# Block-inverse level that joins 32-blocks into 64-blocks in the gated-delta recurrence: work split between the Vector and Scalar engines, with new semaphore counts

A Trainium2 kernel in raw Bass, reviewed for correctness before it was run.

## The reference

~~~python
import jax, jax.numpy as jnp
from jax import lax
import numpy as np
D_MODEL = 1024
BATCH = 1
SEQ = 2048
DEPTH = 1
CHUNK = 64
NORM_EPS = 1e-6
L2_EPS = 1e-6
CONV_WIDTH = D_MODEL // 2
CONV_K = 3
HGRN_HEADS = 4
HGRN_DK = 128
HGRN_DV = 128
HGRN_WIDTH = HGRN_HEADS * HGRN_DK
GDN_QK_HEADS = 4
GDN_V_HEADS = 8
GDN_DK = 128
GDN_DV = 128
GDN_CONV_K = 4
GDN_QK_WIDTH = GDN_QK_HEADS * GDN_DK
GDN_V_WIDTH = GDN_V_HEADS * GDN_DV
N_BRANCHES = 3
IN_SPLITS = (CONV_WIDTH, CONV_WIDTH, CONV_WIDTH, CONV_WIDTH,
             HGRN_WIDTH, HGRN_WIDTH, HGRN_HEADS * HGRN_DV, HGRN_HEADS * HGRN_DV,
             GDN_QK_WIDTH, GDN_QK_WIDTH, GDN_V_WIDTH, GDN_V_HEADS, GDN_V_HEADS, GDN_V_WIDTH,
             N_BRANCHES * D_MODEL)
IN_COLS = sum(IN_SPLITS)
MIN_F = 1e-30
kernel_name = "hybrid_conv_hgrn2_gdn_gated_merge"
def rmsnorm(x, w):
    xf = x.astype(jnp.float32)
    y = xf * lax.rsqrt(jnp.mean(xf * xf, axis=-1, keepdims=True) + NORM_EPS)
    return (y * w.astype(jnp.float32)).astype(x.dtype)
def head_rmsnorm(o, w):
    return o * lax.rsqrt(jnp.mean(o * o, axis=-1, keepdims=True) + NORM_EPS) * w.astype(jnp.float32)
def l2norm(x):
    return x * lax.rsqrt(jnp.sum(x * x, axis=-1, keepdims=True) + L2_EPS)
def masked_exp(diff, mask):
    return jnp.where(mask, jnp.exp(jnp.where(mask, diff, 0.0)), 0.0)
def causal_dwconv(x, w):
    k = w.shape[0]
    return lax.conv_general_dilated(
        x, w[:, None, :].astype(x.dtype), window_strides=(1,), padding=((k - 1, 0),),
        dimension_numbers=('NWC', 'WIO', 'NWC'), feature_group_count=x.shape[-1])
def to_chunks(x, heads):
    b, s, hd = x.shape
    return x.reshape(b, s // CHUNK, CHUNK, heads, hd // heads).transpose(0, 3, 1, 2, 4)
def scalar_chunks(x):
    b, s, h = x.shape
    return x.reshape(b, s // CHUNK, CHUNK, h).transpose(0, 3, 1, 2)
def from_chunks(o):
    b, h, n, l, d = o.shape
    return o.transpose(0, 2, 3, 1, 4).reshape(b, n * l, h, d)
def hgrn2_chunked(q, k, v, log_f):
    g = jnp.cumsum(log_f, axis=-2)
    g_last = g[..., -1:, :]
    q_inter = q * jnp.exp(g)
    k_state = k * jnp.exp(g_last - g)
    causal = jnp.tril(jnp.ones((CHUNK, CHUNK), dtype=bool))[:, :, None]
    mv = lambda a: jnp.moveaxis(a, 2, 0)
    def step(state, inp):
        qc, kc, vc, gc, qi, ks, gl = inp
        diff = gc[..., :, None, :] - gc[..., None, :, :]
        decay = masked_exp(diff, causal)
        scores = jnp.einsum('bhtk,bhtsk,bhsk->bhts', qc, decay, kc)
        o = jnp.einsum('bhts,bhsv->bhtv', scores, vc) + jnp.einsum('bhtk,bhkv->bhtv', qi, state)
        state = jnp.exp(gl)[..., 0, :, None] * state + jnp.einsum('bhsk,bhsv->bhkv', ks, vc)
        return state, o
    b, h = q.shape[0], q.shape[1]
    s0 = jnp.zeros((b, h, q.shape[-1], v.shape[-1]), jnp.float32)
    _, o = lax.scan(step, s0, (mv(q), mv(k), mv(v), mv(g), mv(q_inter), mv(k_state), mv(g_last)))
    return jnp.moveaxis(o, 0, 2)
def gated_delta_chunked(q, k, v, log_a, beta):
    g = jnp.cumsum(log_a, axis=-1)
    g_last = g[..., -1]
    diff = g[..., :, None] - g[..., None, :]
    strict = jnp.tril(jnp.ones((CHUNK, CHUNK), dtype=bool), -1)
    causal = jnp.tril(jnp.ones((CHUNK, CHUNK), dtype=bool))
    decay_strict = masked_exp(diff, strict)
    decay_causal = masked_exp(diff, causal)
    kb = k * beta[..., None]
    m = jnp.einsum('bhntk,bhnsk->bhnts', k, kb) * decay_strict
    eye = jnp.eye(CHUNK, dtype=jnp.float32)
    rhs = jnp.concatenate([v, k * jnp.exp(g)[..., None]], axis=-1)
    sol = lax.linalg.triangular_solve(eye + m, rhs, left_side=True, lower=True, unit_diagonal=True)
    u, w = sol[..., :v.shape[-1]], sol[..., v.shape[-1]:]
    a_qk = jnp.einsum('bhntk,bhnsk->bhnts', q, kb) * decay_causal
    q_inter = q * jnp.exp(g)[..., None]
    k_state = kb * jnp.exp(g_last[..., None] - g)[..., None]
    mv = lambda a: jnp.moveaxis(a, 2, 0)
    def step(state, inp):
        uc, wc, aqk, qi, ks, gl = inp
        e = uc - jnp.einsum('bhlk,bhkv->bhlv', wc, state)
        o = jnp.einsum('bhlk,bhkv->bhlv', qi, state) + jnp.einsum('bhts,bhsv->bhtv', aqk, e)
        state = jnp.exp(gl)[..., None, None] * state + jnp.einsum('bhlk,bhlv->bhkv', ks, e)
        return state, o
    b, h = q.shape[0], q.shape[1]
    s0 = jnp.zeros((b, h, q.shape[-1], v.shape[-1]), jnp.float32)
    _, o = lax.scan(step, s0, (mv(u), mv(w), mv(a_qk), mv(q_inter), mv(k_state), mv(g_last)))
    return jnp.moveaxis(o, 0, 2)
def setup_inputs(seed: int = 0) -> dict:
    key = jax.random.key(seed)
    ks = jax.random.split(key, 16)
    f32 = jnp.float32
    nrm = lambda k, shape, scale: jax.random.normal(k, shape, f32) * scale
    dt = jnp.exp(jax.random.uniform(ks[7], (DEPTH, GDN_V_HEADS), f32, np.log(1e-3), np.log(1e-1)))
    return {
        "x": nrm(ks[0], (BATCH, SEQ, D_MODEL), 1.0),
        "norm_w": 1.0 + nrm(ks[1], (DEPTH, D_MODEL), 0.02),
        "w_in": nrm(ks[2], (DEPTH, D_MODEL, IN_COLS), D_MODEL ** -0.5),
        "b_gate": nrm(ks[3], (DEPTH, N_BRANCHES * D_MODEL), 0.1),
        "conv_a": nrm(ks[4], (DEPTH, CONV_K, CONV_WIDTH), CONV_K ** -0.5),
        "conv_c": nrm(ks[5], (DEPTH, GDN_CONV_K, 2 * GDN_QK_WIDTH + GDN_V_WIDTH), GDN_CONV_K ** -0.5),
        "a_log": jnp.log(jax.random.uniform(ks[6], (DEPTH, GDN_V_HEADS), f32, 1.0, 16.0)),
        "dt_bias": dt + jnp.log(-jnp.expm1(-dt)),
        "lower_bounds": nrm(ks[8], (DEPTH, HGRN_WIDTH), 0.5),
        "hgrn_norm_w": 1.0 + nrm(ks[9], (DEPTH, HGRN_DV), 0.02),
        "gdn_norm_w": 1.0 + nrm(ks[10], (DEPTH, GDN_DV), 0.02),
        "w_out_a": nrm(ks[11], (DEPTH, CONV_WIDTH, D_MODEL), CONV_WIDTH ** -0.5),
        "w_out_b": nrm(ks[12], (DEPTH, HGRN_HEADS * HGRN_DV, D_MODEL), (HGRN_HEADS * HGRN_DV) ** -0.5),
        "w_out_c": nrm(ks[13], (DEPTH, GDN_V_WIDTH, D_MODEL), GDN_V_WIDTH ** -0.5),
        "w_o": nrm(ks[14], (DEPTH, D_MODEL, D_MODEL), D_MODEL ** -0.5),
        "final_norm_w": 1.0 + nrm(ks[15], (D_MODEL,), 0.02),
    }
def reference(x, norm_w, w_in, b_gate, conv_a, conv_c, a_log, dt_bias, lower_bounds,
              hgrn_norm_w, gdn_norm_w, w_out_a, w_out_b, w_out_c, w_o, final_norm_w):
    f32 = jnp.float32
    bsz, seq = x.shape[0], x.shape[1]
    split_idx = tuple(int(s) for s in np.cumsum(IN_SPLITS)[:-1])
    p = jax.nn.softmax(lower_bounds.astype(f32), axis=0)
    lbs = jnp.cumsum(p, axis=0) - p[0]
    for l in range(DEPTH):
        h = rmsnorm(x, norm_w[l])
        proj = jnp.einsum('bsd,dc->bsc', h, w_in[l])
        (a_b, a_c, a_x, a_z, b_q, b_f, b_i, b_z,
         c_q, c_k, c_v, c_beta, c_a, c_z, g_all) = jnp.split(proj, split_idx, axis=-1)
        gates = jax.nn.sigmoid(g_all + b_gate[l]).reshape(bsz, seq, N_BRANCHES, D_MODEL)
        y_a = a_b * causal_dwconv(a_c * a_x, conv_a[l]) * jax.nn.silu(a_z)
        y_a = jnp.einsum('bsc,cd->bsd', y_a, w_out_a[l])
        lb = lbs[l].reshape(1, HGRN_HEADS, 1, 1, HGRN_DK)
        qb = to_chunks(jax.nn.silu(b_q.astype(f32)) * HGRN_DK ** -0.5, HGRN_HEADS)
        fz = to_chunks(b_f.astype(f32), HGRN_HEADS)
        f_gate = lb + (1.0 - lb) * jax.nn.sigmoid(fz)
        log_f = jnp.log(jnp.maximum(f_gate, MIN_F))
        kb = 1.0 - f_gate
        vb = to_chunks(b_i.astype(f32), HGRN_HEADS)
        o_b = from_chunks(hgrn2_chunked(qb, kb, vb, log_f))
        y_b = head_rmsnorm(o_b, hgrn_norm_w[l]).reshape(bsz, seq, -1) * jax.nn.silu(b_z.astype(f32))
        y_b = jnp.einsum('bsc,cd->bsd', y_b.astype(x.dtype), w_out_b[l])
        qkv = jax.nn.silu(causal_dwconv(jnp.concatenate([c_q, c_k, c_v], axis=-1), conv_c[l])).astype(f32)
        qc, kc, vc = jnp.split(qkv, (GDN_QK_WIDTH, 2 * GDN_QK_WIDTH), axis=-1)
        rep = GDN_V_HEADS // GDN_QK_HEADS
        qc = jnp.repeat(l2norm(qc.reshape(bsz, seq, GDN_QK_HEADS, GDN_DK)), rep, axis=2) * GDN_DK ** -0.5
        kc = jnp.repeat(l2norm(kc.reshape(bsz, seq, GDN_QK_HEADS, GDN_DK)), rep, axis=2)
        beta = jax.nn.sigmoid(c_beta.astype(f32))
        log_a = -jnp.exp(a_log[l].astype(f32)) * jax.nn.softplus(c_a.astype(f32) + dt_bias[l].astype(f32))
        o_c = gated_delta_chunked(
            to_chunks(qc.reshape(bsz, seq, -1), GDN_V_HEADS), to_chunks(kc.reshape(bsz, seq, -1), GDN_V_HEADS),
            to_chunks(vc, GDN_V_HEADS), scalar_chunks(log_a), scalar_chunks(beta))
        y_c = head_rmsnorm(from_chunks(o_c), gdn_norm_w[l]).reshape(bsz, seq, -1) * jax.nn.silu(c_z.astype(f32))
        y_c = jnp.einsum('bsc,cd->bsd', y_c.astype(x.dtype), w_out_c[l])
        merged = gates[:, :, 0] * y_a + gates[:, :, 1] * y_b + gates[:, :, 2] * y_c
        x = x + jnp.einsum('bsd,de->bse', merged, w_o[l])
    return rmsnorm(x, final_norm_w)
_drawn_inputs = setup_inputs
def setup_inputs(seed=0):
    import zlib
    import numpy as np
    out = dict(_drawn_inputs(seed))
    spreads = {}
    factors = {'norm_w': 3.089,
     'b_gate': 3.016,
     'hgrn_norm_w': 8.0,
     'gdn_norm_w': 8.0,
     'final_norm_w': 2.861}
    for name, (base, spread) in spreads.items():
        noise = np.random.default_rng([zlib.crc32(name.encode()), seed]).standard_normal(out[name].shape)
        drawn = base * np.exp(spread * noise) if base else spread * noise
        out[name] = __import__('jax').numpy.asarray(drawn.astype(out[name].dtype))
    for name, factor in factors.items():
        out[name] = (out[name] * factor).astype(out[name].dtype)
    return out
~~~

## The kernel before

This version passed the check below.

Parts that the change does not touch are left out, as marked.

~~~python
from contextlib import ExitStack
import concourse.bass as bass
from concourse import mybir
F32 = mybir.dt.float32
F32R = mybir.dt.float32r
I32 = mybir.dt.int32
ALU = mybir.AluOpType
ACT = mybir.ActivationFunctionType
P = 128
LEVELS = P.bit_length() - 1
BLK = 512
EPS = 1e-6
MIN_F = 1e-30
F_SPLIT = 2.0 ** -60
NEG_HALF = -0.5
TABLES = "natural_log_exp_and_others"
SILU_TABLES = "silu_and_others"
SIGMOID_TABLES = "sigmoid_and_others"
class Dims:
    def __init__(self, x, w_in, w_out_a, w_out_b, w_out_c):
        self.seq, self.d = x.shape[1], x.shape[2]
        self.cols = w_in.shape[2]
# ... lines 23 to 107 left out
class Constants:
    def __init__(self, nc, dm, io, keep, c):
        self.nc, self.dm, self.io, self.keep, self.rows = nc, dm, io, keep, vector_rows(dm)
        self.vec = c.enter_context(nc.sbuf_tensor("vec", [P, P], F32))
        self.low = c.enter_context(nc.sbuf_tensor("low", [P, 4, dm.hh], F32))
        sem = lambda n: c.enter_context(nc.semaphore("c_" + n))
# ... lines 114 to 163 left out
def norm_and_transpose(nc, dm, io, keep, h_dram, front):
    rows = vector_rows(dm)
    K, V = dm.kt, dm.vh
    HK, T = K // 2, dm.win
    first = 2 * BLK // P
    per = BLK // P
    XIN, XN, HT, SETS = 4, 3, 2, 3
    bh, bl = front["h_high"], front["h_low"]
    assert T == 2 * first
    with ExitStack() as c:
        sb = lambda n, s, d=F32: c.enter_context(nc.sbuf_tensor(n, s, d))
# ... lines 175 to 181 left out
        ps = [c.enter_context(nc.psum_tensor(f"ps_h{i}", [P, BLK], F32)) for i in range(2 * SETS)]
        ps_s = [c.enter_context(nc.psum_tensor(f"ps_s{i}", [P, BLK], F32)) for i in range(2)]
        sem = lambda n: c.enter_context(nc.semaphore("n_" + n))
# ... lines 185 to 204 left out
        with nc.Block() as block:
# ... lines 206 to 237 left out
            def _(act):
# ... lines 239 to 260 left out
                def keep_small(g):
                    act.wait_ge(summed, per * (g + 1))
                    if g >= 2:
                        act.wait_ge(columns, g - 1)
                    fn(small[:, g % 2, :], ps_s[g % 2][0:2 * V, :], ACT.Copy).then_inc(kept, 1)
                nc.scalar.preload_act_table_set(TABLES)
                after = {4: [lambda: high(P1)], 5: [lambda: high(P2)], 6: [lambda: keep_small(0)], 8: [lambda: high(P3)],
# ... lines 268 to 276 left out
                act.wait_ge(w0_in, 32)
                fn(front["w0_high"][:], front["raw0"][:, 0, 0:HK, :], ACT.Copy).then_inc(w0_high, 1)
                keep_small(3)
            @block.tensor
# ... lines 281 to 389 left out
def project(nc, dm, io, keep, front, h_dram, s_dram, y_dram, g_dram):
# ... lines 391 to 393 left out
    SB, HK = dm.seq // (2 * BLK), K // 2
# ... lines 395 to 408 left out
    N = len(pairs)
# ... lines 410 to 433 left out
    RING = 4
# ... lines 435 to 449 left out
    with ExitStack() as c:
        sb_ = lambda n, s, d=F32: c.enter_context(nc.sbuf_tensor(n, s, d))
# ... lines 452 to 465 left out
        T, V = dm.win, dm.vh
        z = free_ap(t3[:], 0, [[T * V, 6], [1, T * V]])
        bank = lambda n: c.enter_context(nc.psum_tensor(n, [P, BLK], F32))
        X, Y, Z = ([bank(f"p_{n}{i}") for i in range(2)] for n in "xyz")
        own_sems = []
        def sem(n):
            own_sems.append(nc.alloc_semaphore("p_" + n))
# ... lines 473 to 529 left out
        with nc.Block() as block:
# ... lines 531 to 673 left out
            def _(act):
                fn = nc.scalar.activation
                def high_part(p, j):
# ... lines 677 to 680 left out
                    else:
                        act.wait_ge(s_made, 4 * p + {P5: 1, P7: 2, P6: 3, P3: 4}[j])
                    fn(wh(j), place(p, j), ACT.Copy).then_inc(high, 1)
                def token_high(sb, j):
                    of, _ = halves(j)
# ... lines 686 to 689 left out
                    else:
                        act.wait_ge(b_sum, len(sum_order) * (sb - 1) + sum_order.index(j) + 1)
                    fn(high_, exact, ACT.Copy).then_inc(b_high, 1)
                def squash(x, src):
                    wait_slot(act, x)
# ... lines 695 to 702 left out
                def from_x(q):
                    act.wait_ge(prod, product_no[q, P4])
                    if kind[q] == "conv":
                        wait_c_free(act, q, 1, 0)
                        fn(of_unit(q, 1, 0), X[q % 2][:], ACT.Copy).then_inc(x_act, 1)
                    elif kind[q] in ("silu", "gate"):
                        squash((q, 1, 0), X[q % 2][:])
                        pass_on(act, by_act, act_no[q, 1, 0], x_act)
                    elif kind[q] == "forget":
                        wait_slot(act, (q, "v", 0))
                        fn(slot((q, "v", 0)), X[q % 2][:], ACT.Copy).then_inc(by_act, 1)
                        pass_on(act, by_act, act_no[q, "v", 0], x_act)
                def exp_of(q, t):
# ... lines 716 to 774 left out
                for p in range(N):
                    q, more = before(p), p + 1 < N
                    act.wait_ge(prod, product_no[p, P1])
                    if p > 0:
                        act.wait_ge(c11, p)
                    fn(m1[:], X[p % 2][:], ACT.Copy).then_inc(m1_ready, 1)
                    if more:
                        high_part(p + 1, P1)
# ... lines 783 to 795 left out
                    if p >= 2:
                        act.wait_ge(c12, p - 1)
                    fn(u2[:, p % 2, :], X[p % 2][:], ACT.Copy).then_inc(u2_ready, 1)
                    if more:
                        high_part(p + 1, P6)
# ... lines 801 to 808 left out
                    if p > 0:
                        act.wait_ge(c22, p)
                    fn(u3[:], X[p % 2][:], ACT.Copy).then_inc(u3_ready, 1)
                    if not more:
                        act.wait_ge(keys_in, 16)
# ... lines 814 to 1093 left out
BASE = 4
SUB = 1 << BASE
def recur(nc, dm, io, keep, front, lead, s_dram, y_dram):
    tiles, H, Q, V = branch_tiles(dm), dm.hh, dm.qh, dm.vh
    assert H == 4 and Q == 4 and V == 8
    NH, NK, NZ = 5 * H, 2 * Q, 2 * V
    KH, QH, NG, VH, ZH = (tiles[k] for k in ("hk", "hq", "h_neg_g", "hv", "hz"))
    HOP = H * P
    last = P - 1
    win = dm.win
    NB = P // SUB
    pitch = P * P + P
    hw = keep["head_w"]
    ak_dram = nc.dram_tensor("an_scratch", [V * pitch], F32).ap()
    inv_dram = [nc.dram_tensor(f"inverse_scratch{i}", [V * pitch], F32).ap() for i in range(2)]
    with ExitStack() as c:
        sb = lambda n, s, d=F32: c.enter_context(nc.sbuf_tensor(n, s, d))
# ... lines 1111 to 1120 left out
        R, TT, W = sb("R", [P, V, P]), sb("T", [P, V, P]), sb("W", [P, V, P])
# ... lines 1122 to 1124 left out
        yc, yh = front["ring"][:].rearrange("p (u a) (b n) -> p u (a b) n", u=2, n=P), sb("yh", [P, 2, H, P])
        dx, hx, kql = sb("dx", [P, 2, HOP]), sb("hx", [P, 2, HOP]), sb("kql", [P, 2, HOP])
        hx_inv, pairs = sb("hx_inv", [P, HOP]), sb("pairs", [P, P])
        egh, qe, ke, A = sb("egh", [P, H, P]), sb("qe", [P, HOP]), sb("ke", [P, H, P]), sb("A", [P, H, P])
        vht, kht, sqh, SH = (sb(n, [P, H, P]) for n in ("vht", "kht", "sqh", "SH"))
        bank = lambda n: c.enter_context(nc.psum_tensor("b_" + n, [P, 4, P], F32))
        G, HB, M = [bank(f"g{i}") for i in range(2)], [bank(f"h{i}") for i in range(2)], [bank(f"m{i}") for i in range(4)]
        sems, per = {}, {}
        def count(**each):
            for n, k in each.items():
                sems[n], per[n] = c.enter_context(nc.semaphore("r_" + n)), k
        levels = LEVELS - BASE
        steps = 2 * (SUB - 2)
        count(m_ssq=2, m_ga=2, m_gb=2, m_kq=2, m_vt=2, m_ks=2, m_kt=1, m_hvt=1, m_w=2 * levels, m_z=2 * levels,
              m_hs=7, m_e=2, m_o=2, m_ds=2, m_hkt=1, m_ho=1, m_hds=1, m_hn=1, m_n=2)
        count(rn_ready=4, dec_ready=2, eg_ready=2, vt_ready=2, kt_ready=1, hv_ready=1, w_ready=2 * levels,
              h_exp=8, h_inv=1, e_h=1, e_ready=2, kht_ready=1, sqh_ready=1, sqc_ready=2, rnh_ready=2, rnc_ready=4, x_banked=1, x_ready=1, xt_ready=1)
        count(sq_ready=1, la_ready=2, db_ready=1, dm_ready=1, dx_ready=8, qg_ready=1, ks_ready=1, qe_ready=1, ke_ready=1)
        count(qkn_ready=2, ak_ready=2, aq_ready=2, x_set=1, x_step=steps, h_kq=8, h_pred=7, res=8, t_done=2, t_half=4, r_turned=6,
              r_done=2, t1c_ready=2, t1h_ready=1, y_h=1, y_c=2, s_done=8, hs_done=4)
        k_in, ak_out, x_in, x_out, xt_out, r_in, t_in = (c.enter_context(nc.semaphore("r_" + n)) for n in (
            "k_in", "ak_out", "x_in", "x_out", "xt_out", "r_in", "t_in"))
        h_in, z_in = ([c.enter_context(nc.semaphore(f"r_{n}{u}")) for u in range(2)] for n in ("h_in", "z_in"))
        yh_out, yc_out = lead["y_out"]
        lead_done, zeroed, zero_out, split, m_col, col_exp, cols, pairs_set = (c.enter_context(nc.semaphore("r_" + n)) for n in (
            "lead_done", "zeroed", "zero_out", "split", "m_col", "col_exp", "cols", "pairs_set"))
        def wait(engine, w, name, k):
            if w * per[name] + k > 0:
                engine.wait_ge(sems[name], w * per[name] + k)
        flat = lambda t: t[:].rearrange("p a b -> p (a b)")
        four = lambda t, g: t[:, 4 * g:4 * g + 4, :]
        ab = keep["ab"][:, 0:win * 2 * V].rearrange("p (w c) -> p w c", c=2 * V)
        exp_bank = {2: M[3], 3: M[1], 4: M[2], 5: M[3], 6: M[1]}
        growth = lambda l: flat(exp_bank[l]) if l in exp_bank else hx[:, l % 2, :]
        XP = lambda v: free_ap((M[0] if v > 0 else G[1])[0:V * NB, 0, :], 0, [[SUB, SUB], [1, SUB]])
        diagonal = lambda d: bass.AP(d.tensor, d.offset, [[SUB * P + SUB, V * NB], [P, SUB], [1, SUB]])
        whole = lambda d: bass.AP(d.tensor, d.offset, [[P, P], [pitch, V], [1, P]])
        with nc.Block() as block:
            @block.sync
            def _(sp):
                cut = lambda w: bass.ds(w * P, P)
                of_c = tiles["q"]
                def load_k(w):
                    wait(sp, w - 1, "qkn_ready", 2)
                    wait(sp, w - 1, "sq_ready", 1)
                    sp.dma_start(kin[:], s_dram[of_c:of_c + NK, :, cut(w)].rearrange("t p n -> p t n")).then_inc(k_in, 16)
# ... lines 1171 to 1182 left out
                def blocks_out(v):
                    wait(sp, v, "ak_ready", 2)
                    sp.dma_start(whole(ak_dram), ak[:, v % 2, :, :]).then_inc(ak_out, 16)
                    sp.wait_ge(ak_out, 16 * (v + 1))
                    wait(sp, v - 1, "x_step", steps)
                    sp.dma_start(X[:], diagonal(ak_dram)).then_inc(x_in, 16)
                def inverses_back(v):
# ... lines 1190 to 1199 left out
                    wait(sp, v - 1, "m_w", 2 * levels)
                    sp.dma_start(TT[:], whole(inv_dram[1])).then_inc(t_in, 16)
                    sp.wait_ge(x_out, 16 * (v + 1))
                    wait(sp, v - 1, "m_e", 2)
# ... lines 1204 to 1235 left out
            def _(pool):
# ... lines 1237 to 1254 left out
                def differences(w, l):
# ... lines 1256 to 1259 left out
                    if l < LEVELS:
# ... lines 1261 to 1263 left out
                        tt(free_ap(dx[:, l % 2, :], 0, halves), left, mid, ALU.subtract)
                        tt(free_ap(dx[:, l % 2, :], b, halves), mid, right, ALU.subtract).then_inc(sems["dx_ready"], 1)
                    else:
                        end = free_ap(hin[:, u, NG, :], last, [[P, H], [0, P]])
# ... lines 1268 to 1277 left out
                def state_operands(w):
# ... lines 1279 to 1282 left out
                    if w + 1 == win:
                        return
                    wait(pool, w, "h_exp", LEVELS + 1)
                    wait(pool, w - 1, "m_hkt", 1)
                    tt(flat(ke), hin[:, u, KH:KH + H, :].rearrange("p h n -> p (h n)"), hx[:, LEVELS % 2, :], ALU.mult).then_inc(sems["ke_ready"], 1)
                pool.wait_ge(split, 2)
                log_decays(0)
# ... lines 1290 to 1321 left out
            def _(pe):
# ... lines 1323 to 1327 left out
                def norms(v):
                    wait(pe, v, "sq_ready", 1)
                    wait(pe, v - 2, "s_done", 8)
                    if v == 1:
                        wait(pe, 0, "aq_ready", 2)
                    for g in range(2):
                        mm(M[g][:], keep["ones"][:], sq[:, g, :], start=True, stop=True).then_inc(sems["m_ssq"], 1)
# ... lines 1335 to 1338 left out
                def decays_between(v):
                    wait(pe, v, "la_ready", 2)
                    wait(pe, v, "rn_ready", 3)
                    for g in range(2):
                        wait(pe, v - 1, "res", 4 * g + 4)
                        sum_parts(M[g], later_r, g).then_inc(sems["m_gb"], 1)
                def decays_from_start(v):
# ... lines 1346 to 1350 left out
                def products_kq(v):
                    wait(pe, v, "qkn_ready", 2)
                    for g in range(2):
                        wait(pe, v, "dec_ready", g + 1)
# ... lines 1355 to 1387 left out
                def scores(w, l):
                    if l == 0:
                        wait(pe, w, "h_kq", 2)
                        wait(pe, w - 1, "sqh_ready", 1)
                        wait(pe, w - 1, "t1h_ready", 1)
                    else:
                        wait(pe, w, "h_kq", l + 2)
                        if l == 1:
                            wait(pe, w - 1, "y_h", 1)
                        else:
                            wait(pe, w, "h_pred", l - 1)
                    for h in range(H):
                        cut = slice(h * P, (h + 1) * P)
# ... lines 1401 to 1406 left out
                            blocks = lambda at: kql[:, l % 2, at + h * P // 2:at + (h + 1) * P // 2]
                            x = mm(HB[l % 2][0:P // 2, h, 0:P // 2], blocks(0), blocks(HOP // 2), start=True, stop=True)
                        else:
                            n = 1 << l
                            x = mm(HB[l % 2][:, h, 0:P // 2].rearrange("p (a b) -> p a b", b=n), a,
                                   free_ap(kql[:, l % 2, :], h * P + n, [[2 * n, P // (2 * n)], [1, n]]), start=True, stop=True)
                    x.then_inc(sems["m_hs"], 1)
                def level_w(w, l):
                    i = 2 * (l - BASE)
                    if i == 0:
                        pe.wait_ge(t_in, 16 * (w + 1))
                        wait(pe, w, "ak_ready", 2)
                    for g in range(2):
                        if i == 0:
                            wait(pe, w - 1, "y_c", g + 1)
                        elif l == 5:
                            wait(pe, w, "t_done", g + 1)
                        else:
                            wait(pe, w, "t_half", 2 * g + 2)
                            wait(pe, w, "r_turned", 2 * g + 4)
                        for h in range(4 * g, 4 * g + 4):
                            b = 1 << l
                            if l == LEVELS - 1:
                                x = mm(G[g][P // 2:P, h % 4, 0:P // 2], ak[:, w % 2, h, P // 2:P], TT[:, h, 0:P // 2], start=True, stop=True)
                                continue
                            x = mm(G[g][:, h % 4, 0:P // 2].rearrange("p (a b) -> p a b", b=b), ak[:, w % 2, h, :],
                                   free_ap(TT[:, h, :], 0, [[2 * b, P // (2 * b)], [1, b]]), start=True, stop=True)
                        x.then_inc(sems["m_w"], 1)
                def level_z(w, l):
                    i = 2 * (l - BASE)
                    if i == 0:
                        pe.wait_ge(r_in, 16 * (w + 1))
                    for g in range(2):
                        wait(pe, w, "w_ready", i + g + 1)
                        if l == 5:
                            wait(pe, w, "r_turned", g + 1)
                        for h in range(4 * g, 4 * g + 4):
                            if l == LEVELS - 1:
                                x = mm(G[g][0:P // 2, h % 4, 0:P // 2], W[P // 2:P, h, 0:P // 2], R[P // 2:P, h, P // 2:P], start=True, stop=True)
                            elif l == 5:
                                x = mm(G[g][0:P // 2, h % 4, 0:P // 2].rearrange("p (a b) -> p a b", b=32), W[:, h, 0:P // 2],
                                       free_ap(R[:, h, :], 32, [[64, 2], [1, 32]]), start=True, stop=True)
                            else:
                                x = mm(G[g][:, h % 4, 0:P // 2], R[:, h, :], W[:, h, 0:P // 2], start=True, stop=True)
                        x.then_inc(sems["m_z"], 1)
                def products_e(w):
                    for g in range(2):
                        wait(pe, w, "r_done", g + 1)
                        wait(pe, w, "res", 4 * g + 4)
                        for h in range(4 * g, 4 * g + 4):
                            x = mm(G[g][:, h % 4, :], R[:, h, :], r[:, h, :], start=True, stop=True)
                        x.then_inc(sems["m_e"], 1)
                def products_o(w, g):
                    wait(pe, w, "e_ready", g + 1)
                    if w + 1 < win:
                        wait(pe, w + 1, "eg_ready", g + 1)
                    else:
                        wait(pe, w, "hv_ready", 1)
                        wait(pe, w, "kt_ready", 1)
                    wait(pe, w, "h_kq", (6, 7)[g])
                    if g == 0:
                        wait(pe, w, "qg_ready", 1)
                        wait(pe, w, "aq_ready", 2)
                    for h in range(4 * g, 4 * g + 4):
                        mm(M[2 + g][:, h % 4, :], S[:, h, :], qg[:, h, :], start=True, stop=False)
                        x = mm(M[2 + g][:, h % 4, :], e[:, h, :], aq[:, w % 2, h, :], start=False, stop=True)
                    x.then_inc(sems["m_o"], 1)
                def products_ds(w, g):
                    if g == 1:
                        wait(pe, w, "ks_ready", 1)
                        wait(pe, w, "h_kq", 8)
                        wait(pe, w + 1, "aq_ready", 2)
                    else:
                        wait(pe, w + 1, "xt_ready", 1)
# ... lines 1481 to 1493 left out
                def products_ho(w):
                    wait(pe, w, "qe_ready", 1)
                    wait(pe, w, "hv_ready", 1)
                    wait(pe, w, "h_pred", 7)
                    wait(pe, w - 1, "hs_done", 4)
                    for h in range(H):
# ... lines 1500 to 1577 left out
            def _(act):
# ... lines 1579 to 1581 left out
                def key_norms(v):
                    wait(act, v - 1, "qkn_ready", 2)
                    for g in range(2):
                        wait(act, v, "m_ssq", g + 1)
# ... lines 1586 to 1588 left out
                def decays_between(v):
                    if v > 0:
                        wait(act, v - 1, "ak_ready", 2)
                        wait(act, v - 1, "aq_ready", 2)
                    for g in range(2):
                        wait(act, v, "m_gb", g + 1)
# ... lines 1595 to 1600 left out
                def level_exp(w, l):
                    wait(act, w, "dx_ready", l + 1)
                    more = w + 1 < win
                    if l == 0:
                        wait(act, w - 1, "h_kq", 2)
                        fn(hx_inv[:], dx[:, 0, :], ACT.Exp, scale=-1.0).then_inc(sems["h_inv"], 1)
                    elif l == 1:
                        wait(act, w - 1, "ke_ready", 1)
                    elif l == 2:
                        wait(act, w + 1, "eg_ready", 2) if more else wait(act, w, "kt_ready", 1)
                    elif l == 3:
                        wait(act, w + 1, "aq_ready", 2) if more else wait(act, w, "res", 8)
                    elif l == 4:
                        wait(act, w + 1, "eg_ready", 1) if more else wait(act, w, "hv_ready", 1)
                    else:
                        wait(act, w, "h_kq", {5: 4, 6: 5, 7: 3}[l])
                    fn(growth(l), dx[:, l % 2, :], ACT.Exp).then_inc(sems["h_exp"], 1)
                def copy_w(w, l):
                    for g in range(2):
                        wait(act, w, "m_w", 2 * (l - BASE) + g + 1)
                        rows = slice(P // 2 if l == LEVELS - 1 else 0, P)
                        fn(four(W, g)[rows, :, 0:P // 2], G[g][rows, :, 0:P // 2], ACT.Copy).then_inc(sems["w_ready"], 1)
                def copy_v(w):
                    for g in range(2):
                        wait(act, w, "m_vt", g + 1)
                        fn(four(vt, g), M[2 + g][:], ACT.Copy).then_inc(sems["vt_ready"], 1)
                def copy_k(w):
                    wait(act, w, "m_kt", 1)
                    fn(kt[:], M[3][:], ACT.Copy).then_inc(sems["kt_ready"], 1)
                def copy_hv(w):
                    wait(act, w, "m_hvt", 1)
                    fn(vht[:], M[2][:], ACT.Copy).then_inc(sems["hv_ready"], 1)
                def from_start_h(w):
                    wait(act, w - 1, "hs_done", 4)
                    act.wait_ge(h_in[w % 2], 16 * (w // 2) + 16)
                    fn(egh[:], hin[:, w % 2, NG:NG + H, :], ACT.Exp, scale=-1.0).then_inc(sems["e_h"], 1)
                def copy_e(w):
                    for g in range(2):
                        wait(act, w, "m_e", g + 1)
                        fn(four(e, g), G[g][:], ACT.Copy, scale=-1.0).then_inc(sems["e_ready"], 1)
                def square_c(w, g):
                    wait(act, w, "m_o", g + 1)
                    fn(four(sqc, g), M[2 + g][:], ACT.Square).then_inc(sems["sqc_ready"], 1)
                def blocks_in(v):
                    wait(act, v, "x_set", 1)
                    if v > 0:
                        wait(act, v, "aq_ready", 2)
                    fn(XP(v), X[:], ACT.Copy).then_inc(sems["x_banked"], 1)
                def inverses_out(v):
                    wait(act, v, "x_step", steps)
                    if v > 0:
                        act.wait_ge(x_out, 16 * v)
                        act.wait_ge(xt_out, 16 * v)
                    fn(XI[:], XP(v), ACT.Copy).then_inc(sems["x_ready"], 1)
                    fn(XT[:], free_ap(XP(v), 0, [[1, SUB], [SUB, SUB]]), ACT.Copy).then_inc(sems["xt_ready"], 1)
                def copy_hk(w):
                    wait(act, w, "m_hkt", 1)
                    fn(kht[:], G[1][:], ACT.Copy).then_inc(sems["kht_ready"], 1)
                def square_h(w):
                    wait(act, w, "m_ho", 1)
# ... lines 1661 to 1689 left out
                for w in range(win):
                    v = w + 1
                    if w > 0:
                        copy_v(w)
                        rstd_h(w - 1)
                    copy_w(w, 4)
                    if w > 0:
                        copy_k(w)
                    if 0 < w < win - 1:
                        decays_between(v)
                    if w > 0:
                        copy_hv(w)
                        level_exp(w, 1)
                        from_start_h(w)
                    if 0 < w < win - 1:
                        decays_from_start(v)
                    if w > 0:
                        level_exp(w, 2)
                    copy_w(w, 5)
                    level_exp(w, 3)
                    level_exp(w, 4)
                    copy_w(w, 6)
                    if v < win:
                        blocks_in(v)
                    level_exp(w, 5)
                    level_exp(w, 6)
                    if v < win:
                        level_exp(w, 7)
                    copy_e(w)
                    square_c(w, 0)
                    if v < win:
                        inverses_out(v)
                    square_c(w, 1)
                    if v < win:
                        copy_hk(w)
                    rstd_c(w, 0)
                    square_h(w)
                    rstd_c(w, 1)
                    if v + 1 < win:
# ... lines 1729 to 1733 left out
            def _(dve):
# ... lines 1735 to 1737 left out
                def keys(v):
# ... lines 1739 to 1744 left out
                    for g in range(2):
                        wait(dve, v, "rn_ready", 2 * g + 2)
                        tt(qkn[:, g, :].rearrange("p (h n) -> p h n", n=P), kin[:, Q * g:Q * g + Q, :],
                           rn[:, g, :].rearrange("p (h n) -> p h n", n=P), ALU.mult).then_inc(sems["qkn_ready"], 1)
                def product(g, part):
                    return free_ap(M[g][:, part, :], 0, [[2 * P, 2], [0, 2], [1, P]])
                two = lambda t, g: four(t, g).rearrange("p (a b) n -> p a b n", b=2)
                def an_keys(v):
# ... lines 1753 to 1756 left out
                    for g in range(2):
                        wait(dve, v, "m_kq", g + 1)
                        tt(two(ak[:, v % 2, :, :], g), product(g, 1), two(dec, g), ALU.mult).then_inc(sems["ak_ready"], 1)
                def an_queries(v):
                    wait(dve, v - 2, "m_o", 2)
                    for g in range(2):
                        tt(two(aq[:, v % 2, :, :], g), product(g, 0), two(dec, g), ALU.mult).then_inc(sems["aq_ready"], 1)
                def unit_diagonal(v):
                    dve.wait_ge(x_in, 16 * (v + 1))
                    nc.vector.memset(free_ap(X[:], 0, [[SUB + 1, SUB]]), 1.0).then_inc(sems["x_set"], 1)
                def substitute(v, rows):
                    for j in rows:
# ... lines 1769 to 1771 left out
                        else:
                            wait(dve, v, "x_step", at)
                        n = SUB - 1 - j
                        above = free_ap(XP(v), j + 1, [[SUB, j], [1, n]])
                        tt(part[:, 0:j, 0:n], free_ap(X[:], j, [[SUB, j], [0, n]]), free_ap(XP(v), j * SUB + j + 1, [[0, j], [1, n]]),
                           ALU.mult).then_inc(sems["x_step"], 1)
                        wait(dve, v, "x_step", at + 1)
                        tt(above, above, part[:, 0:j, 0:n], ALU.add).then_inc(sems["x_step"], 1)
                def residual(w):
                    wait(dve, w, "vt_ready", 2)
                    for h in range(V):
                        if h % 4 == 0:
                            wait(dve, w, "m_ks", h // 4 + 1)
                        stt(r[:, h, :], M[h // 4][:, h % 4, :], col[:, 0, w, h:h + 1], vt[:, h, :], ALU.mult, ALU.add).then_inc(sems["res"], 1)
                def pair_kq(w):
                    rows = lambda at: hin[:, w % 2, at:at + H, :].rearrange("p h n -> p (h n)")
                    dve.wait_ge(h_in[w % 2], 16 * (w // 2) + 16)
                    wait(dve, w - 1, "m_hs", 7)
                    wait(dve, w, "h_inv", 1)
                    tt(kql[:, 0, :], rows(KH), hx_inv[:], ALU.mult).then_inc(sems["h_kq"], 1)
                    wait(dve, w, "h_exp", 1)
                    tt(kql[:, 1, :], rows(QH), hx[:, 0, :], ALU.mult).then_inc(sems["h_kq"], 1)
                def pair_scores(w):
                    wait(dve, w - 1, "m_ho", 1)
                    wait(dve, w, "m_hs", 1)
                    tt(A[:], HB[0][:], free_ap(pairs[:], 0, [[0, H], [1, P]]), ALU.mult).then_inc(sems["h_pred"], 1)
                def level_kq(w, l):
                    b = 1 << l
# ... lines 1800 to 1803 left out
                    apart = lambda t: t.rearrange("p (a n b) -> p n a b", a=2, b=b)
                    tt((apart if l == LEVELS - 2 else shape)(kql[:, l % 2, :]), kq, shape(growth(l)), ALU.mult).then_inc(sems["h_kq"], 1)
                def level_pred(w, l):
                    wait(dve, w, "h_pred", l)
                    wait(dve, w, "m_hs", l + 1)
                    if l == LEVELS - 1:
                        nc.vector.tensor_copy(A[0:P // 2, :, P // 2:P], HB[l % 2][0:P // 2, :, 0:P // 2]).then_inc(sems["h_pred"], 1)
                    elif l == LEVELS - 2:
                        n = 1 << l
                        nc.vector.tensor_copy(A[0:n, :, n:2 * n], HB[l % 2][0:n, :, 0:n])
                        nc.vector.tensor_copy(A[2 * n:3 * n, :, 3 * n:P], HB[l % 2][n:2 * n, :, n:2 * n]).then_inc(sems["h_pred"], 1)
                    else:
                        n = 1 << l
                        blocks = lambda at, step, heads: free_ap(at, 0, [[heads, H], [step, P // (2 * n)], [1, n]])
                        pred(blocks(A[:, 0, n:P], 2 * n, P), blocks(masks["upper"][:, l, n:P], 2 * n, 0).bitcast(I32),
                             blocks(HB[l % 2][:, 0, :], n, P)).then_inc(sems["h_pred"], 1)
                def level_32(w):
                    for g in range(2):
                        wait(dve, w, "m_z", g + 1)
                        blocks = lambda at, step, heads: free_ap(at, 0, [[heads, 4], [step, P // (2 * SUB)], [1, SUB]])
                        pred(blocks(TT[:, 4 * g, :], 2 * SUB, P), blocks(masks["lower"][:, 0, :], 2 * SUB, 0).bitcast(I32),
                             blocks(G[g][:, 0, :], SUB, P)).then_inc(sems["t_done"], 1)
                        wait(dve, w, "t_done", g + 1)
                        nc.vector.transpose(four(R, g).rearrange("p h n -> p (h n)"), four(TT, g).rearrange("p h n -> p (h n)")
                                            ).then_inc(sems["r_turned"], 1)
                def level_64(w):
                    for g in range(2):
                        wait(dve, w, "m_z", 2 + g + 1)
                        for at in (0, 64):
                            left, right, packed = slice(at, at + 32), slice(at + 32, at + 64), slice(at // 2, at // 2 + 32)
                            nc.vector.tensor_copy(R[left, 4 * g:4 * g + 4, right], G[g][packed, :, packed]).then_inc(sems["r_turned"], 1)
                            nc.vector.transpose(TT[right, 4 * g:4 * g + 4, left], G[g][packed, :, packed]).then_inc(sems["t_half"], 1)
                def level_128(w):
                    for g in range(2):
                        wait(dve, w, "m_z", 4 + g + 1)
                        nc.vector.tensor_copy(R[0:P // 2, 4 * g:4 * g + 4, P // 2:P], G[g][0:P // 2, :, 0:P // 2]).then_inc(sems["r_done"], 1)
                def weigh_c(w):
                    u = w % 2
                    if w < 2:
                        for k in (2 * u, 2 * u + 1):
                            dve.wait_ge(front["out_done"][k], front["out_total"][k])
                    if w >= 2:
                        dve.wait_ge(yc_out[u], 16 * (w // 2))
                    for g in range(2):
                        wait(dve, w, "sqc_ready", g + 1)
                        stt(yc[:, u, 4 * g:4 * g + 4, :], M[2 + g][:], hw[:, 1:2], zin[:, u, V + 4 * g:V + 4 * g + 4, :], ALU.mult,
                            ALU.mult).then_inc(sems["t1c_ready"], 1)
                def weigh_h(w):
                    u = w % 2
                    if w >= 2:
# ... lines 1854 to 1956 left out
def merge(nc, dm, io, keep, front, lead, y_dram, g_dram, out):
    D, T, R = dm.d // P, dm.blk, BLK // P
    NY = dm.wa + dm.hh + dm.vh
    assert dm.wa == dm.hh == 4 and dm.vh == 8 and dm.kt == D == 8 and dm.d == 2 * BLK
    UNITS, SLOTS = 4 * D * T, 3
    with ExitStack() as c:
        sb = lambda n, s, d=F32: c.enter_context(nc.sbuf_tensor("m_" + n, s, d))
# ... lines 1964 to 1973 left out
        Q = [c.enter_context(nc.psum_tensor(f"b_o{i}", [P, 2, BLK], F32)) for i in range(4)]
        sem = lambda n: c.enter_context(nc.semaphore("m_" + n))
# ... lines 1976 to 1991 left out
        with nc.Block() as block:
# ... lines 1993 to 2154 left out
            def _(act):
                fn = nc.scalar.activation
                def y_highs(tb, k):
# ... lines 2158 to 2163 left out
                    for j in range(2):
                        cut = slice(4 * k + 2 * j, 4 * k + 2 * j + 2)
                        fn(yh[:, cut, :], raw(yl(cut.start, cut.stop)), ACT.Copy).then_inc(y_high, 1)
                def w_highs(u):
                    if u % SLOTS == 2:
# ... lines 2169 to 2171 left out
                    if u >= SLOTS:
                        act.wait_ge(unit_done, u - SLOTS + 1)
                    fn(wh[:, u % SLOTS, :, :], wraw(u), ACT.Copy).then_inc(w_high, 1)
                def block_start(tb):
                    for k in range(4):
# ... lines 2177 to 2190 left out
                for tb in range(T):
                    for i in range(SLOTS, 4):
                        w_highs(4 * D * tb + i)
                    for d in range(D):
# ... lines 2195 to 2197 left out
                        if tb == 0:
                            for k in of_o[d]:
                                act.wait_ge(o_in[k % 2], 16 * (k // 2) + 16)
                                fn(oh[:, k, :], xr[:, k % 2, :], ACT.Copy).then_inc(o_high, 1)
                    if tb + 1 < T:
                        block_start(tb + 1)
# ... lines 2204 to 2259 left out
def hybrid_trunk(nc, io, out):
    dm = Dims(io["x"], io["w_in"], io["w_out_a"], io["w_out_b"], io["w_out_c"])
    h_dram = nc.dram_tensor("h_scratch", [dm.kt, P, dm.seq], F32).ap()
    s_dram = nc.dram_tensor("branch_scratch", [branch_tiles(dm)["end"], P, dm.seq], F32).ap()
    y_dram = nc.dram_tensor("y_scratch", [dm.wa + dm.hh + dm.vh, P, dm.seq], F32).ap()
    g_dram = nc.dram_tensor("gate_scratch", [3 * dm.kt, P, dm.seq], F32).ap()
    with ExitStack() as c:
        sb = lambda n, s, d=F32: c.enter_context(nc.sbuf_tensor(n, s, d))
# ... lines 2268 to 2274 left out
        out_done = [c.enter_context(nc.semaphore(f"p_out_done{r}")) for r in range(4)]
        with ExitStack() as f:
            fb = lambda n, s, d: f.enter_context(nc.sbuf_tensor(n, s, d))
# ... lines 2278 to 2286 left out
        y_out = [[c.enter_context(nc.semaphore(f"r_{n}_out{u}")) for u in range(2)] for n in ("yh", "yc")]
# ... lines 2288 to 2290 left out
_INS = ["x", "norm_w", "w_in", "b_gate", "conv_a", "conv_c", "a_log", "dt_bias", "lower_bounds",
        "hgrn_norm_w", "gdn_norm_w", "w_out_a", "w_out_b", "w_out_c", "w_o", "final_norm_w"]
def kernel(**inputs):
# ... lines 2294 to 2299 left out
    for name in _INS:
        a = _np.ascontiguousarray(inputs[name])
        arrays[f"in_{name}_dram"] = a
        io[name] = nc.dram_tensor(f"in_{name}_dram", a.shape, _mybir.dt.from_np(a.dtype), kind="ExternalInput").ap()
    out = nc.dram_tensor("out_0_dram", inputs["x"].shape, _mybir.dt.float32, kind="ExternalOutput").ap()
# ... lines 2305 to 2308 left out
~~~

## The change

The change shortens the Vector engine's part of the triangular block inverse. After the level-5 product, the two off-diagonal 32×32 blocks per head are now copied from PSUM into `R` by the Scalar engine in a new `copy_r`. The Vector engine keeps only the one transpose into `TT` that the last level reads. The tensor engine can start the level-6 first product once that transpose is done, and waits for the `R` copies only before the second product.

~~~diff
--- before.py
+++ after.py
@@ -1139,9 +1139,9 @@
               m_hs=7, m_e=2, m_o=2, m_ds=2, m_hkt=1, m_ho=1, m_hds=1, m_hn=1, m_n=2)
         count(rn_ready=4, dec_ready=2, eg_ready=2, vt_ready=2, kt_ready=1, hv_ready=1, w_ready=2 * levels,
               h_exp=8, h_inv=1, e_h=1, e_ready=2, kht_ready=1, sqh_ready=1, sqc_ready=2, rnh_ready=2, rnc_ready=4, x_banked=1, x_ready=1, xt_ready=1)
         count(sq_ready=1, la_ready=2, db_ready=1, dm_ready=1, dx_ready=8, qg_ready=1, ks_ready=1, qe_ready=1, ke_ready=1)
-        count(qkn_ready=2, ak_ready=2, aq_ready=2, x_set=1, x_step=steps, h_kq=8, h_pred=7, res=8, t_done=2, t_half=4, r_turned=6,
+        count(qkn_ready=2, ak_ready=2, aq_ready=2, x_set=1, x_step=steps, h_kq=8, h_pred=7, res=8, t_done=2, t_half=2, r_turned=2, r_copied=4,
               r_done=2, t1c_ready=2, t1h_ready=1, y_h=1, y_c=2, s_done=8, hs_done=4)
         k_in, ak_out, x_in, x_out, xt_out, r_in, t_in = (c.enter_context(nc.semaphore("r_" + n)) for n in (
             "k_in", "ak_out", "x_in", "x_out", "xt_out", "r_in", "t_in"))
         h_in, z_in = ([c.enter_context(nc.semaphore(f"r_{n}{u}")) for u in range(2)] for n in ("h_in", "z_in"))
@@ -1421,10 +1421,9 @@
                             wait(pe, w - 1, "y_c", g + 1)
                         elif l == 5:
                             wait(pe, w, "t_done", g + 1)
                         else:
-                            wait(pe, w, "t_half", 2 * g + 2)
-                            wait(pe, w, "r_turned", 2 * g + 4)
+                            wait(pe, w, "t_half", g + 1)
                         for h in range(4 * g, 4 * g + 4):
                             b = 1 << l
                             if l == LEVELS - 1:
                                 x = mm(G[g][P // 2:P, h % 4, 0:P // 2], ak[:, w % 2, h, P // 2:P], TT[:, h, 0:P // 2], start=True, stop=True)
@@ -1439,8 +1438,10 @@
                     for g in range(2):
                         wait(pe, w, "w_ready", i + g + 1)
                         if l == 5:
                             wait(pe, w, "r_turned", g + 1)
+                        elif l == LEVELS - 1:
+                            wait(pe, w, "r_copied", 2 * g + 2)
                         for h in range(4 * g, 4 * g + 4):
                             if l == LEVELS - 1:
                                 x = mm(G[g][0:P // 2, h % 4, 0:P // 2], W[P // 2:P, h, 0:P // 2], R[P // 2:P, h, P // 2:P], start=True, stop=True)
                             elif l == 5:
@@ -1619,8 +1620,15 @@
                     for g in range(2):
                         wait(act, w, "m_w", 2 * (l - BASE) + g + 1)
                         rows = slice(P // 2 if l == LEVELS - 1 else 0, P)
                         fn(four(W, g)[rows, :, 0:P // 2], G[g][rows, :, 0:P // 2], ACT.Copy).then_inc(sems["w_ready"], 1)
+                def copy_r(w):
+                    for g in range(2):
+                        wait(act, w, "m_z", 2 + g + 1)
+                        wait(act, w, "r_turned", g + 1)
+                        for at in (64, 0):
+                            left, right, packed = slice(at, at + 32), slice(at + 32, at + 64), slice(at // 2, at // 2 + 32)
+                            fn(R[left, 4 * g:4 * g + 4, right], G[g][packed, :, packed], ACT.Copy).then_inc(sems["r_copied"], 1)
                 def copy_v(w):
                     for g in range(2):
                         wait(act, w, "m_vt", g + 1)
                         fn(four(vt, g), M[2 + g][:], ACT.Copy).then_inc(sems["vt_ready"], 1)
@@ -1706,8 +1714,9 @@
                     if w > 0:
                         level_exp(w, 2)
                     copy_w(w, 5)
                     level_exp(w, 3)
+                    copy_r(w)
                     level_exp(w, 4)
                     copy_w(w, 6)
                     if v < win:
                         blocks_in(v)
@@ -1828,12 +1837,9 @@
                                             ).then_inc(sems["r_turned"], 1)
                 def level_64(w):
                     for g in range(2):
                         wait(dve, w, "m_z", 2 + g + 1)
-                        for at in (0, 64):
-                            left, right, packed = slice(at, at + 32), slice(at + 32, at + 64), slice(at // 2, at // 2 + 32)
-                            nc.vector.tensor_copy(R[left, 4 * g:4 * g + 4, right], G[g][packed, :, packed]).then_inc(sems["r_turned"], 1)
-                            nc.vector.transpose(TT[right, 4 * g:4 * g + 4, left], G[g][packed, :, packed]).then_inc(sems["t_half"], 1)
+                        nc.vector.transpose(TT[32:64, 4 * g:4 * g + 4, 0:32], G[g][0:32, :, 0:32]).then_inc(sems["t_half"], 1)
                 def level_128(w):
                     for g in range(2):
                         wait(dve, w, "m_z", 4 + g + 1)
                         nc.vector.tensor_copy(R[0:P // 2, 4 * g:4 * g + 4, P // 2:P], G[g][0:P // 2, :, 0:P // 2]).then_inc(sems["r_done"], 1)
~~~

## The check

The check is the build for the chip, then a run in the instruction-level simulator with its race detector on. The run must end, and the outputs must be finite and agree with the reference within bounds. The ways it can end:

A. it passes
B. a data race: two accesses to the same memory (SBUF, PSUM or DRAM) that nothing orders, a PSUM bank conflict among them
C. a semaphore race: a wait that different increments can meet, or an increment or clear that is not ordered with a wait and can change what the wait sees
D. deadlock or hang: instructions wait on each other for ever, whether the build finds the cycle, the simulator stops, or the run times out
E. NaN or inf turns up in an output or on the way
F. wrong values: finite, but they differ from the reference by more than the check allows
G. a read of memory that was never written or still holds another tile's data, or an access out of bounds
H. the build refuses the kernel: no space, an operand or instruction that the hardware rules do not allow, or a check of the builder such as low-precision accumulation
I. the chip stops the program with an error

## The review, before the run

**What level 6 needs.** `level_w(w, 6)` reads `TT[:, h, 0:P // 2]`, so of level 5's transposes only `TT[32:64, :, 0:32]` matters. Dropping `TT[96:128, :, 64:96]` is safe. `level_z(w, 6)` reads `R[64:128, h, 64:128]`, which needs the `at = 64` copy. `products_e` reads all of `R`. The slices and values equal the old ones.

**Counts per window.**
- `t_half`: two increments, waits `g + 1`. Safe.
- `r_turned`: only the two increments of `level_32` remain. Waits are `g + 1` in `level_z(5)` and in `copy_r`. Safe in the shown code.
- `r_copied`: four increments from ACT in order, waits 2 and 4. Safe. The wait of 4 also covers `products_e`, which comes later on PE.

**`R` in SBUF.** ACT's writes follow `r_turned` (the DVE transpose) and `m_z` 3 and 4 (PE's level-5 reads of `R`). `level_128` writes a disjoint block. The next load of `R` waits for `m_e`, which follows `r_copied` through PE. Safe.

**`TT` in SBUF.** The transpose follows `m_z`, hence PE's `level_w(5)` reads. The reload waits for `m_w`, which follows `t_half`. Safe.

**PE overwriting `G[g]`.** `level_z(6)` writes `G[g][0:64]` after `r_copied` 2g+2, and after `t_half` g+1 earlier on PE. `level_w(6)` writes `G[g][64:128]` and no longer waits for the copies. It can therefore run while ACT reads partitions 0 to 63 of the same bank. The quadrants differ, which the chip permits, but a check by whole bank would object.

**Deadlock.** `copy_r` now stands before `level_exp(w, 4)` and waits for level 5's `m_z`. A cycle would arise if PE ran `scores(w, 4)` before `level_z(w, 5)`. That PE order is not shown, but it is unlikely. The `r_turned` wait adds nothing to the `m_z` wait, because `level_z(w, 5)` already waits for `r_turned` g+1 before its product increments `m_z`.

**Operands.** The `at = 64` copy reads partitions 32 to 63 and writes 64 to 95. Both starts are multiples of 32. ACT writes fp32 to SBUF, which is ordinary. One extra semaphore should fit.

**Least trusted place: two engines reading `G[g]`, quadrant 0.** DVE runs `nc.vector.transpose(TT[32:64, ...], G[g][0:32, :, 0:32])` after `m_z` 2+g+1. ACT's second copy, `at = 0`, reads `G[g][0:32, :, 0:32]` after the same `m_z` and `r_turned` g+1. That `r_turned` comes from `level_32`, before the transpose. Neither engine waits for the other, and ACT has no wait on `t_half`.

The Trainium skill's PSUM page says two engines on one bank and quadrant collide even when both read. The order `(64, 0)` only makes the overlap less likely in time: each access covers 128 elements per partition, and DVE may arrive late.

An indirect order might exist through `level_exp(w, 3)`, which waits for `aq_ready` of window w+1, if `an_queries` follows `level_64` on DVE. The last window has no such cover, since there the wait is `res` 8. `decays_between` for the next window depends on `res`, and it precedes `copy_w(w, 5)` on ACT. So `residual` comes before `level_64` on DVE, and `res` says nothing about the transpose.

The old code kept both reads on DVE. Elsewhere the kernel orders such pairs: `weigh_c` waits for `sqc_ready` before reading `M[2 + g]`, although its inputs do not include the squares. The cure would be a wait on `t_half` g+1 before the `at = 0` copy. The remaining doubt is whether the detector counts unordered reads by two engines.

Chances: A 31%, B 57%, C 1%, D 5%, E 0%, F 2%, G 1%, H 3%, I 0%.

Forecast: B

## The result

The version failed with a data race.

~~~text
PsumBankConflict: PSUM bank conflict (core 0): Activation READ(b_g0) and the earlier DVE READ(b_g0) both use PSUM bank 0, partitions 0-31, and nothing orders them: the earlier instruction is DVE instruction #1234 and engine Activation is only synchronized with DVE instructions through #1231. Two engines may not access one 2048-byte PSUM bank within the same 32-partition quadrant at the same time, reads included and whether or not their bytes overlap (here partitions 0-31 on DVE and 0-31 on Activation): the bank is one single-ported RAM per partition and the hardware does not arbitrate. On trn2 the NEFF runs to completion and NRT reports TRAINIUM_NC_ERROR_TYPE_PSUM_COLLISION (NRT_EXEC_COMPLETED_WITH_ERR, code 1004), a colliding read can return corrupted data and a colliding Activation or DVE write is mostly dropped; measured for every pairing of a PE write, an Activation read or write and a DVE read or write in one block, clean across quadrants and across banks. Order the two with a semaphore wait, or put them on different banks. (neuron-cc's scheduler fences such pairs, in a pass concourse does not run; Tile serializes the accesses to each PSUM bank.)
Prior Instruction I-23896 : DVE StreamTranspose wait:S[r_m_z]>=3 out=[dt.float32@T_set+32768:[[1024, 32], [128, 4], [1, 32]]] in=[dt.float32@b_g0_set:[[512, 32], [128, 4], [1, 32]]]  update:S[r_t_half]++1
Current Instruction I-22118 : ACT Activation out=[dt.float32@R_set+32:[[1024, 32], [128, 4], [1, 32]]] in=[dt.float32@b_g0_set:[[512, 32], [128, 4], [1, 32]], 0, 1, 0] func=ActivationFunctionType.Copy  update:S[r_r_copied]++1
~~~

## The repair

A later version passed the same check. Against the failing version:

~~~diff
--- before.py
+++ after.py
@@ -1617,19 +1617,19 @@
                         wait(act, w, "h_kq", {5: 4, 6: 5, 7: 3}[l])
                     fn(growth(l), dx[:, l % 2, :], ACT.Exp).then_inc(sems["h_exp"], 1)
                 def copy_w(w, l):
                     for g in range(2):
                         wait(act, w, "m_w", 2 * (l - BASE) + g + 1)
                         rows = slice(P // 2 if l == LEVELS - 1 else 0, P)
                         fn(four(W, g)[rows, :, 0:P // 2], G[g][rows, :, 0:P // 2], ACT.Copy).then_inc(sems["w_ready"], 1)
                 def copy_r(w):
                     for g in range(2):
-                        wait(act, w, "m_z", 2 + g + 1)
+                        wait(act, w, "t_half", g + 1)
                         wait(act, w, "r_turned", g + 1)
                         for at in (64, 0):
                             left, right, packed = slice(at, at + 32), slice(at + 32, at + 64), slice(at // 2, at // 2 + 32)
                             fn(R[left, 4 * g:4 * g + 4, right], G[g][packed, :, packed], ACT.Copy).then_inc(sems["r_copied"], 1)
                 def copy_v(w):
                     for g in range(2):
                         wait(act, w, "m_vt", g + 1)
                         fn(four(vt, g), M[2 + g][:], ACT.Copy).then_inc(sems["vt_ready"], 1)
                 def copy_k(w):
~~~

## Why

**The fault.** The change split two reads of one PSUM region between two engines and left no semaphore between them. Before it, `level_64` did both on the Vector engine: a `tensor_copy` and a `transpose` of `G[g][packed, :, packed]`, in one engine's order. After it, the Vector engine keeps this line:

`nc.vector.transpose(TT[32:64, 4 * g:4 * g + 4, 0:32], G[g][0:32, :, 0:32]).then_inc(sems["t_half"], 1)`

`copy_r` on the Scalar engine reads the same partitions when `at` is 0. Its only waits are `wait(act, w, "m_z", 2 + g + 1)` and `wait(act, w, "r_turned", g + 1)`.

Neither wait names the transpose. `m_z` comes from the tensor engine, and the transpose waits on that same value, so it releases both engines and puts neither behind the other. After the change `r_turned` is incremented only by `level_32`. The level-5 product already waits for it (`wait(pe, w, "r_turned", g + 1)`), so it adds nothing beyond `m_z`.

**Reading the message.** `levels` is 7 − 4 = 3, so `m_z` advances by 6 per window. The transpose waits for `S[r_m_z]>=3`, which is 6·0 + 2 + 0 + 1: window 0, `g` = 0. Its output offset 32768 is partition 32 at 1024 elements per row, that is `TT[32:64]`.

The Scalar instruction writes `R_set+32`, which is partition 0, column 32. That is the `at = 0` copy into `R[0:32, ..., 32:64]`. It belongs to window 0 as well, since the window-1 copy waits for `r_turned` 3, a later Vector increment. Both read `b_g0` at partitions 0 to 31, hence PSUM bank 0 in one quadrant. The `at = 64` copy reads partitions 32 to 63 and does not meet the transpose.

The tool says the Scalar engine is ordered with Vector instructions through #1231, and the transpose is #1234. In window 0, `level_exp(0, 3)` has already waited for `aq_ready` of window 1, because `assert T == 2 * first` makes the window count 16. So that wait did not cover the transpose.

**The repair.** One line does it: the `m_z` wait becomes `wait(act, w, "t_half", g + 1)`. `t_half` is incremented when the transpose completes, so the copy starts after the read has ended. Dropping `m_z` loses nothing, because the transpose itself waited for `m_z` 2 + g + 1.

This is a real ordering edge and it cures the conflict. It also holds back the `at = 64` copy, which did not need it. The reverse direction was already ordered: `level_128` waits for a later `m_z`, and the tensor engine issues that product only after `r_copied`.

The kept `r_turned` wait, the order `(64, 0)`, the counts `t_half=2`, `r_turned=2`, `r_copied=4` and the moved tensor-engine waits have nothing to do with the fault. The repaired version keeps them all and passed.

**Not settled.** The Vector engine's main loop is left out, so which instruction is #1231 cannot be named. The printed message reports one conflict. The code for `g` = 1 and for later windows has the same shape, but no run shows those trips failing.

## On a chip

It could do harm on a chip: the Trainium skill's PSUM page reports that a Scalar read and a Vector read on one bank and quadrant collide, that the run completes with status 1004, and that colliding readers mostly get wrong data, which here would land in `R` or `TT`. The tool shows only that nothing orders the two reads; whether they overlap in time on silicon is not run.

## The review in hindsight

The review was right on the letter and on the pair of instructions. The deciding step was to ask who increments `r_turned` after the change: "That `r_turned` comes from `level_32`, before the transpose. Neither engine waits for the other, and ACT has no wait on `t_half`." It also gave a cure close to the real one, a `t_half` wait before the `at = 0` copy.

It left two doubts open: whether the detector counts unordered reads, which the message settles with "reads included", and an indirect order through the `aq_ready` wait in `level_exp(w, 3)`. The run closes the second too: the conflict came in window 0, where that wait was taken. The Vector loop is left out, so keeping the doubt was fair.

One argument beside it is incomplete as written. To show that the last window had no cover, the review said of `decays_between` that "it precedes `copy_w(w, 5)` on ACT". That call stands under `if 0 < w < win - 1:`, so it does not run in the last window, nor in window 0. It shows the Vector order in the other windows, and reaches the last one only if the Vector loop, which is left out, keeps one order throughout. The forecast did not depend on it.

## What to carry to other kernels

When work on a PSUM tile moves from one engine to another, list every access to each bank and 32-partition quadrant again, reads and writes, reads against reads included. Two consumers that wait on the same producer semaphore are both released by it and are not ordered with each other by that wait. Check which instruction increments each semaphore after the change: a wait on an earlier step of the other engine does not cover that engine's later read.
